# A change to a kernel

A Trainium2 kernel in Tile. Each change is traced through the code before it is run; then its result is given, and at the end why.

## The inputs

From the reference program:

~~~python
D_MODEL = 1024
BATCH = 1
SEQ = 512
DEPTH = 2
EPS = 1e-6
GM_WIDTH = 512
GM_GROUPS = 4
GM_GROUP_DIM = GM_WIDTH // GM_GROUPS
GM_CHUNK = 128
SSM_INNER = 1024
SSM_HEAD_DIM = 64
SSM_HEADS = SSM_INNER // SSM_HEAD_DIM
SSM_GROUPS = 2
SSM_STATE = 128
SSM_CONV = 4
SSM_CONV_DIM = SSM_INNER + 2 * SSM_GROUPS * SSM_STATE
SSM_CHUNK = 128
DA_HEADS = 4
DA_HEAD_DIM = 64
DA_V_DIM = 2 * DA_HEAD_DIM
DA_QK_WIDTH = DA_HEADS * 2 * DA_HEAD_DIM
DA_WIDTH = DA_HEADS * DA_V_DIM
ROPE_DIM = DA_HEAD_DIM // 4
ROPE_THETA = 500000.0
Q_BLOCK = 128
N_BRANCH = 3
IN_SIZES = (GM_WIDTH, GM_WIDTH, SSM_INNER, SSM_CONV_DIM, SSM_HEADS, DA_QK_WIDTH, DA_QK_WIDTH, DA_WIDTH, N_BRANCH * D_MODEL)
IN_DIM = sum(IN_SIZES)
FFN_DIM = 2816
FFN_CONV = 3
GROUP_WIDTH = D_MODEL // 2
D_MIX = 3 * GROUP_WIDTH
BLOCK = 128
RMS_EPS = 1e-6
NEG_INF = -1e30
MLA_HEADS = 8
MLA_NOPE_DIM = 64
MLA_ROPE_DIM = 32
MLA_QK_DIM = MLA_NOPE_DIM + MLA_ROPE_DIM
MLA_V_DIM = 64
MLA_Q_LORA = 256
MLA_KV_LORA = 128
def setup_inputs(seed=0):
    out = dict(first_inputs(seed))
    for name, value in second_inputs(seed + 1).items():
        if name != "x":
            out[name + "_2"] = value
    return out
def setup_inputs(seed=0):
    import zlib
    import numpy as np
    out = dict(_drawn_inputs(seed))
    spreads = {}
    factors = {'gm_v_norm_g': 3.641,
     'ssm_conv_b': 2.909,
     'da_lambda': 5.764,
     'ffn_conv_b': 2.833,
     'norm_g_2': 4.779,
     'mla_q_a_norm_2': 25.238,
     'mla_kv_a_norm_2': 27.442,
     'mla_q_norm_2': 24.798,
     'mla_k_norm_2': 25.443,
     'swa_q_norm_2': 39.779,
     'swa_k_norm_2': 39.856,
     'swa_sinks_2': 62.272}
    for name, (base, spread) in spreads.items():
        noise = np.random.default_rng([zlib.crc32(name.encode()), seed]).standard_normal(out[name].shape)
        drawn = base * np.exp(spread * noise) if base else spread * noise
        out[name] = jnp.asarray(drawn.astype(out[name].dtype))
    for name, factor in factors.items():
        out[name] = (out[name] * factor).astype(out[name].dtype)
    return out
~~~

## The kernel

This version passes the check below. Parts that the changes do not touch are left out, as marked.

~~~python
import heapq
import math
from contextlib import ExitStack
import numpy as np
import concourse.bass as bass
import concourse.tile as tile
from concourse import mybir
from concourse._compat import with_exitstack
F32 = mybir.dt.float32
F32R = mybir.dt.float32r
I32 = mybir.dt.int32
AF = mybir.ActivationFunctionType
ALU = mybir.AluOpType
AX = mybir.AxisListType
PSUM = bass.MemoryType.PSUM
P = 128
T = 512
NT = T // P
D = 1024
KD = D // P
EPS = 1e-6
NSLOT = 68
NPM = 4
GM = 512
SSM = 1024
NH = 16
HD = 64
FFN = 2816
KF = FFN // P
C_U, C_V, C_Z, C_XBC, C_DT, C_GATE = 0, 512, 1024, 2048, 3584, 5136
MH, MQ = 8, 96
MSCALE = MQ ** -0.5
# ... lines 33 to 42 left out
    def rope(inv):
        ang = (pos[:, None] * inv[None, :]).astype(f).astype(np.float64)
        c, s = np.cos(ang).astype(f), np.sin(ang).astype(f)
        r = np.stack([c, s, -s], axis=0).reshape(3, NT, P, inv.size)
        return np.ascontiguousarray(r.transpose(2, 1, 0, 3)).reshape(P, -1)
# ... lines 48 to 57 left out
def columns(v):
    return v.reshape(-1, P, *v.shape[1:]).swapaxes(0, 1).reshape(P, -1)
def rows(v):
    return np.broadcast_to(v.reshape(1, -1), (P, v.size))
PACK = {
# ... lines 63 to 75 left out
PACKED = {src for items in PACK.values() for _, src, _, _ in items}
def lay_out(inputs):
    data = {n: np.ascontiguousarray(inputs[n]) for n in _INS if n not in PACKED}
    for key, items in PACK.items():
        data[key] = np.ascontiguousarray(np.stack(
            [np.concatenate([f(inputs[src][l]) for _, src, f, _ in items], axis=1) for l in range(2)]))
    kvb = data["mla_w_kvb_2"]
    data["mla_w_kvb_2"] = np.ascontiguousarray(kvb.reshape(*kvb.shape[:2], 8, 2, 64).swapaxes(2, 3).reshape(kvb.shape))
    data.update(shape_consts())
    return data
class _Eng:
    def __init__(self, rec, key, real):
        self.rec, self.key, self.real = rec, key, real
    def __getattr__(self, name):
        return lambda *args, **kw: self.rec.record(self.key, self.real, name, args, kw)
class Op:
    __slots__ = ("seq", "prio", "eng", "fn", "cost", "lat", "bufs", "succ", "cnt", "ready", "start", "dma", "table")
class Order:
    HOP = 170.0
    TABLES = {AF.Gelu_apprx_tanh: 0, AF.Silu: 1, AF.Exp: 2}
    HOPS = {("pe", "act"): 197.0, ("pe", "dve"): 196.0, ("act", "dve"): 150.0, ("dve", "act"): 130.0,
            ("act", "pe"): 270.0, ("dve", "pe"): 285.0}
    FREED = {"pe": 197.0, "act": 270.0, "dve": 285.0}
    SAME = {"dve": 127.0, "act": 153.0}
    def __init__(self, nc):
        self.nc = nc
        self.ops, self.hist, self.caps, self.rows = [], {}, {}, {}
        self.bonus = 0
        self.tensor = _Eng(self, "pe", nc.tensor)
        self.vector = _Eng(self, "dve", nc.vector)
        self.scalar = _Eng(self, "act", nc.scalar)
        self.gpsimd = _Eng(self, "pool", nc.gpsimd)
        self.sync = _Eng(self, "sp", nc.sync)
    def note(self, ap, tag, cap, row):
        name = ap.tensor.name
        self.caps[name] = (tag, cap)
        self.rows[name] = row
        return ap
    def span(self, ap):
        row = self.rows[ap.tensor.name]
        lo = ap.offset % row
        return lo, lo + 1 + sum((n - 1) * abs(st) for st, n in list(ap.ap)[1:])
    @staticmethod
    def free(ap):
        n = 1
        for d in ap.shape[1:]:
            n *= d
        return n
    def cost(self, key, name, out, ins, kw):
# ... lines 125 to 128 left out
        if key == "pe":
# ... lines 130 to 133 left out
            return 2 * max(n / 1.2 + 2.5, 109.0)
        aps = sum(1 for k in ("scale", "bias", "scalar", "scalar1", "scalar2") if isinstance(kw.get(k), bass.AP))
        if key == "act":
            return 0.833 * n + (52 if psum else 93) + 93 * aps + (93 if kw.get("accum_out") is not None else 0)
# ... lines 138 to 142 left out
        fast = name in ("tensor_copy", "tensor_scalar", "tensor_scalar_mul", "tensor_scalar_add", "tensor_single_scalar")
        return (0.52 if fast and not psum and not two else 1.04) * n + 68 + 61 * min(aps, 1)
    def record(self, key, real, name, args, kw):
        after = kw.pop("after", None)
# ... lines 147 to 191 left out
    def hop(self, op, s, kind):
        if op.dma is not None:
            return self.HOP
        if op.eng == s.eng:
            return self.SAME.get(op.eng, 0.0) if kind else 0.0
        return self.HOPS.get((op.eng, s.eng), self.HOP)
# ... lines 198 to 331 left out
    KEEP = ("pe", "dve", "act", "pool", "sp")
    def issue(self, tc):
        edge = mybir.DependencyInfo(mybir.DependencyClass.NoSync, mybir.DependencyReason.DATA)
        last = {}
        for op in self.schedule():
            f, args, kw = op.fn
            ins = f(*args, **kw).ins
            if op.eng in self.KEEP and op.eng in last:
                tc.add_manual_dep(ins, last[op.eng], edge, reason="order")
            last[op.eng] = ins.name
class Kern:
    def __init__(self, ctx, tc, a):
# ... lines 344 to 346 left out
        self.cp = e(tc.tile_pool(name="cp", bufs=1))
        self.wp = e(tc.tile_pool(name="wp", bufs=1))
        self.heap = e(tc.tile_pool(name="heap", bufs=NSLOT))
        self.sp = e(tc.tile_pool(name="sp", bufs=1))
        self.dp = e(tc.tile_pool(name="dp", bufs=2, space=bass.MemoryType.DRAM))
        self.pm = e(tc.tile_pool(name="pm", bufs=NPM, space=PSUM))
        self.px = e(tc.tile_pool(name="px", bufs=8 - NPM, space=PSUM))
        self.n = 0
        w = a["cst"].shape[1]
        self.ident = self.tile(self.cp, [P, P], F32, "ident", "ident", 1)
# ... lines 357 to 359 left out
        self.cst = c = self.tile(self.cp, [P, w], F32, "cst", "cst", 1)
# ... lines 361 to 364 left out
        self.ones_r = self.tile(self.cp, [P, P], F32R, "ones_r", "ones_r", 1)
# ... lines 366 to 368 left out
    def tile(self, pool, shape, dt, name, tag, cap):
        self.n += 1
        t = pool.tile(shape, dt, name=f"{name}_{self.n}", tag=tag, bufs=cap)
        row = 1
        for d in shape[1:]:
            row *= d
        return self.nc.note(t, tag, cap, row)
    def slot(self, name, shape=None, dt=F32):
        return self.tile(self.heap, shape or [P, T], dt, name, "s", NSLOT)
    def small(self, name, n, dt=F32):
        if n <= 16:
            return self.tile(self.sp, [P, n], dt, name, "m16", 64)
        return self.tile(self.sp, [P, n], dt, name, "m64", 24)
    def param(self, name, n):
        return self.tile(self.cp, [P, n], F32, name, name, 1)
    def pmain(self):
        return self.tile(self.pm, [P, T], F32, "pm", "pm", NPM)
    def pmix(self):
        return self.tile(self.px, [P, T], F32, "px", "px", 8 - NPM)
    def pack(self, key, l, eng=None):
        items = PACK[key]
        t = self.param(key, sum(i[3] for i in items))
        (eng or self.nc.gpsimd).dma_start(out=t, in_=self.a[key][l])
        q, o = {}, 0
        for nm, _, _, n in items:
            q[nm] = t[:, o:o + n]
            o += n
        return q
# ... lines 397 to 410 left out
    def split(self, src, name, hi_eng="s"):
        nc = self.nc
        sh = [src.shape[0], src.shape[-1]]
        h = self.slot(name + "h", sh, F32R)
        l = self.slot(name + "l", sh, F32R)
        if hi_eng == "s":
            nc.scalar.copy(out=h, in_=src)
        else:
            nc.vector.tensor_copy(out=h, in_=src)
        nc.vector.tensor_sub(out=l, in0=src, in1=h.bitcast(F32))
        return h, l
    def split_scaled(self, src, scale, name):
        nc = self.nc
        h, l = self.slot(name + "h", dt=F32R), self.slot(name + "l", dt=F32R)
        nc.scalar.activation(out=h, in_=src, func=AF.Copy, scale=scale)
        nc.vector.scalar_tensor_tensor(out=l, in0=src, scalar=scale, in1=h.bitcast(F32), op0=ALU.mult, op1=ALU.subtract)
        return h, l
    def wload(self, w, k0, nk, cols, bonus=1000000):
# ... lines 429 to 431 left out
        wr = self.tile(self.wp, [P, nk, n], F32, "wr", "wr", 4)
# ... lines 433 to 437 left out
        wh = self.tile(self.wp, [P, nk, n], F32R, "wh", "wh", 3)
        wl = self.tile(self.wp, [P, nk, n], F32R, "wl", "wl", 3)
# ... lines 440 to 443 left out
    def mm3(self, ps, ah, al, bh, bl, first, last):
        mm = self.nc.tensor.matmul
        mm(ps, ah, bh, start=first, stop=False)
        mm(ps, ah, bl, start=False, stop=False)
        return mm(ps, al, bh, start=False, stop=last)
    def evict(self, f, j, ps):
        nc = self.nc
        keep, nc.bonus = nc.bonus, 1000000
        f(j, ps)
        nc.bonus = keep
    def fm(self, w, cols, xs, evict, pre=None):
        K = len(xs)
        nt = sum(c[1] for c in cols) // P
        ps = [self.pmix() if self.alt else self.pmain() for _ in range(nt)]
        for k0 in range(0, K, 2):
            wh, wl = self.wload(w, k0, 2, cols)
            for j in range(nt):
                s = slice(j * P, (j + 1) * P)
                for kk in range(2):
                    k = k0 + kk
                    op = self.mm3(ps[j], wh[:, kk, s], wl[:, kk, s], xs[k][0], xs[k][1], k == 0, k == K - 1)
                if k0 + 2 == K:
                    self.evict(evict, j, ps[j])
            if k0 == 0 and pre is not None:
                pre(op)
    def tm(self, w, c0, n, xs, evict, pre=None):
        K = len(xs)
        ps = [self.pmain() for _ in range(NT)]
        for k0 in range(0, K, 2):
            if self.early is not None:
                pair, self.early = [(wh[:, 0, :], wl[:, 0, :]) for wh, wl in self.early], None
            else:
                wh, wl = self.wload(w, k0, 2, [(c0, n)])
                pair = [(wh[:, kk, :], wl[:, kk, :]) for kk in range(2)]
            for t in range(NT):
                s = slice(t * P, (t + 1) * P)
                for kk in range(2):
                    k = k0 + kk
                    op = self.mm3(ps[t][:, :n], xs[k][0][:, s], xs[k][1][:, s], *pair[kk],
                                  k == 0, k == K - 1)
                if k0 + 2 == K:
                    self.evict(evict, t, ps[t])
            if k0 == 0 and pre is not None:
                pre(op)
    def sumsq(self, x):
        nc = self.nc
        if self.ssq is None:
            self.ssq = self.slot("ssq")
            nc.scalar.activation(out=self.ssq, in_=x, func=AF.Square)
        else:
            t = self.slot("sq")
            nc.scalar.activation(out=t, in_=x, func=AF.Square)
            nc.vector.tensor_add(out=self.ssq, in0=self.ssq, in1=t)
    def norm(self, x, gain, spill=True):
# ... lines 498 to 513 left out
        for part, first in ((rh, True), (rl, False)):
            dg = self.slot("dg", [P, NT, P], F32R)
            nc.vector.tensor_tensor(out=dg, in0=self.ident.unsqueeze(1).to_broadcast([P, NT, P]),
                                    in1=part.bitcast(F32).unsqueeze(2).to_broadcast([P, NT, P]), op=ALU.mult)
            nc.tensor.matmul(pb, self.ones_r, dg.rearrange("p t s -> p (t s)"), start=first, stop=not first)
        rb = self.slot("rb")
        nc.scalar.copy(out=rb, in_=pb)
        if spill:
            d = self.tile(self.dp, [P, KD, T], F32, "xd", "xd", 2)
# ... lines 523 to 525 left out
        def scaled():
            out = []
            for k in range(KD):
                h = self.slot("h")
                nc.vector.scalar_tensor_tensor(out=h, in0=x[k], scalar=gain[:, k:k + 1], in1=rb, op0=ALU.mult, op1=ALU.mult)
                out.append(self.split(h, "h"))
            return out
        return raw, r, rb, scaled
    def residual(self, w, xs):
        nc = self.nc
        new = [None] * KD
        for half in range(2):
            xr = []
            def pre(op, half=half, xr=xr):
                nc.bonus = 2000000
                for j in range(4):
                    x = self.slot("xr")
                    nc.sync.dma_start(out=x, in_=self.xd[:, half * 4 + j, :], after=op)
                    xr.append(x)
                nc.bonus = 0
            def f(j, ps, half=half, xr=xr):
                nc.vector.tensor_add(out=xr[j], in0=ps, in1=xr[j])
                self.sumsq(xr[j])
                new[half * 4 + j] = xr[j]
            self.fm(w, [(half * 512, 512)], xs, f, pre)
        return new
    def transpose_to(self, tiles, f0, fn=P):
        nc = self.nc
        ps = self.pmix()
        for t in range(NT):
            nc.tensor.transpose(ps[:fn, t * P:(t + 1) * P], tiles[t][:, f0:f0 + fn], self.ident)
        return ps
    def heads_evict(self, ps, nh, hd, gain, dst, ms, r=None, rs=None):
        nc = self.nc
        p3 = ps.rearrange("p (h d) -> p h d", d=hd)
        sq = self.slot("hsq", [P, nh * hd])
        nc.scalar.activation(out=sq, in_=ps, func=AF.Square, scale=hd ** -0.5 if rs is None else rs)
        nc.vector.tensor_reduce(out=ms, in_=sq.rearrange("p (h d) -> p h d", d=hd), axis=AX.X, op=ALU.add)
        g = gain.unsqueeze(1).to_broadcast([P, nh, hd])
        if r is None:
            nc.vector.tensor_tensor(out=dst, in0=p3, in1=g, op=ALU.mult)
        else:
            nc.vector.scalar_tensor_tensor(out=dst, in0=p3, scalar=r, in1=g, op0=ALU.mult, op1=ALU.mult)
    def rope(self, x, nh, half, tab, tok):
        nc = self.nc
        c, s, ns = (tab[:, tok, j, :] for j in range(3))
        x4 = x.rearrange("p h (c f) -> p h c f", c=2)
        A = self.slot("ra", [P, nh, 2, half])
        B = self.slot("rb", [P, nh, 2, half])
        nc.vector.tensor_tensor(out=A, in0=x4, in1=c.unsqueeze(1).unsqueeze(1).to_broadcast([P, nh, 2, half]), op=ALU.mult)
        nc.vector.tensor_tensor(out=B[:, :, 0, :], in0=x4[:, :, 1, :], in1=ns.unsqueeze(1).to_broadcast([P, nh, half]), op=ALU.mult)
        nc.vector.tensor_tensor(out=B[:, :, 1, :], in0=x4[:, :, 0, :], in1=s.unsqueeze(1).to_broadcast([P, nh, half]), op=ALU.mult)
        nc.vector.tensor_tensor(out=x4, in0=A, in1=B, op=ALU.add)
    def softmax_block(self, ps, bias, scale, init, mn, ssum, n):
        nc = self.nc
        p = self.slot("p", [P, n])
        nc.vector.tensor_tensor_reduce(out=p, in0=ps, in1=bias, scale=-scale, scalar=init,
                                       op0=ALU.add, op1=ALU.min, accum_out=mn)
        nc.scalar.activation(out=p, in_=p, func=AF.Exp, bias=mn, scale=-1.0, accum_out=ssum)
        return p
    def transpose_p(self, p, nb, eng):
        nc = self.nc
        ps = self.pmix()
        for b in range(nb):
            nc.tensor.transpose(ps[:, b * P:(b + 1) * P], p[:, b * P:(b + 1) * P], self.ident)
        pt = self.slot("pt", [P, nb * P])
        if eng == "s":
            nc.scalar.copy(out=pt, in_=ps[:, :nb * P])
        else:
            nc.vector.tensor_copy(out=pt, in_=ps[:, :nb * P])
        return pt
    def load_params1(self, l):
        nc = self.nc
        q = self.pn if l == 0 else self.pack("pn", l)
        q.update(self.pack("pa", l, nc.sync if l == 0 else None))
        q.update(self.pack("pb", l, nc.sync if l == 0 else None))
        lam_init = 0.8 - 0.6 * math.exp(-0.3 * l)
        d2 = self.small("d2", 2)
        tmp = self.slot("lamt", [P, 64])
        for j in range(2):
            nc.vector.scalar_tensor_tensor(out=tmp, in0=q["lam"][:, 128 * j:128 * j + 64], scalar=1.0,
                                           in1=q["lam"][:, 128 * j + 64:128 * j + 128],
                                           op0=ALU.mult, op1=ALU.mult, accum_out=d2[:, j:j + 1])
        nc.scalar.activation(out=d2, in_=d2, func=AF.Exp)
        q["nlam"] = self.param("nlam", 1)
        nc.vector.tensor_sub(out=q["nlam"], in0=d2[:, 1:2], in1=d2[:, 0:1])
        nc.vector.tensor_scalar_add(out=q["nlam"], in0=q["nlam"], scalar1=-lam_init)
        q["nega"] = self.param("nega", NH)
        nc.scalar.activation(out=q["nega"], in_=q["alog"], func=AF.Exp)
        nc.vector.tensor_scalar_mul(out=q["nega"], in0=q["nega"], scalar1=-1.0)
        q["slg2"] = self.param("slg2", 128)
        nc.vector.tensor_scalar_mul(out=q["slg2"], in0=q["slg"], scalar1=1.0 - lam_init)
        q["wt"] = self.param("wt", 512)
        nc.vector.tensor_tensor(out=q["wt"].rearrange("p (g t) -> p g t", g=4), in0=q["ws"].rearrange("p (g t) -> p g t", g=4),
                                in1=self.tri.unsqueeze(1).to_broadcast([P, 4, P]), op=ALU.mult)
        return q
    def gm_mix(self, q, u, v):
        nc = self.nc
        ms = self.small("gms", NT)
        for t in range(NT):
            sq = self.slot("gsq")
            nc.scalar.activation(out=sq, in_=v[t], func=AF.Square, scale=GM ** -0.5, accum_out=ms[:, t:t + 1])
        nc.vector.tensor_scalar_add(out=ms, in0=ms, scalar1=EPS)
        r = self.rsqrt(ms, NT)
        for t in range(NT):
            nc.vector.scalar_tensor_tensor(out=v[t], in0=v[t], scalar=r[:, t:t + 1], in1=q["vg"],
                                           op0=ALU.mult, op1=ALU.mult)
        y = []
        for g in range(4):
            s = slice(g * P, (g + 1) * P)
            ps = self.pmix()
            for t in range(NT):
                nc.tensor.matmul(ps[:, t * P:(t + 1) * P], v[t][:, s], q["wt"][:, s], start=True, stop=True)
            m = self.slot("gmm")
            nc.vector.tensor_tensor(out=m.rearrange("p (t s) -> p t s", t=NT), in0=ps.rearrange("p (t s) -> p t s", t=NT),
                                    in1=q["bs"][:, s].unsqueeze(1).to_broadcast([P, NT, P]), op=ALU.add)
            nc.vector.tensor_mul(out=u[g], in0=m, in1=u[g])
            y.append(u[g])
        return y
    def split_t(self, tiles, nf, name):
        return [self.split(self.transpose_to(tiles(f), (f % 4) * P), name) for f in range(nf)]
    def dt_prep(self, q, dtr):
        nc = self.nc
        n = NT * NH
        v = nc.vector
        x = self.small("dtx", n)
        v.tensor_tensor(out=x.rearrange("p (t h) -> p t h", t=NT), in0=dtr.rearrange("p (t h) -> p t h", t=NT),
                        in1=q["dtb"].unsqueeze(1).to_broadcast([P, NT, NH]), op=ALU.add)
        e = self.small("dte", n)
        nc.scalar.activation(out=e, in_=x, func=AF.Abs)
        nc.scalar.activation(out=e, in_=e, func=AF.Exp, scale=-1.0)
        d = self.small("dtd", n)
        v.tensor_scalar_add(out=d, in0=e, scalar1=2.0)
        v.reciprocal(out=d, in_=d)
        z = self.small("dtz", n)
        v.tensor_mul(out=z, in0=e, in1=d)
        z2 = self.small("dtz2", n)
        v.tensor_mul(out=z2, in0=z, in1=z)
        pl = self.small("dtp", n)
        ks = [1.0 / 17, 1.0 / 15, 1.0 / 13, 1.0 / 11, 1.0 / 9, 1.0 / 7, 1.0 / 5, 1.0 / 3]
        v.tensor_scalar_mul(out=pl, in0=z2, scalar1=ks[0])
        for kf in ks[1:]:
            v.scalar_tensor_tensor(out=pl, in0=pl, scalar=kf, in1=z2, op0=ALU.add, op1=ALU.mult)
        v.scalar_tensor_tensor(out=pl, in0=pl, scalar=1.0, in1=z, op0=ALU.add, op1=ALU.mult)
        v.tensor_scalar_max(out=x, in0=x, scalar1=0.0)
        dt = self.small("dt", n)
        v.scalar_tensor_tensor(out=dt, in0=pl, scalar=2.0, in1=x, op0=ALU.mult, op1=ALU.add)
        da = self.small("da", n)
        v.tensor_tensor(out=da.rearrange("p (t h) -> p t h", t=NT), in0=dt.rearrange("p (t h) -> p t h", t=NT),
                        in1=q["nega"].unsqueeze(1).to_broadcast([P, NT, NH]), op=ALU.mult)
        return dt, da
    def ssd(self, q, xbc, dtr):
        nc = self.nc
        dt, da = self.dt_prep(q, dtr)
        n = NT * NH
        ps = self.pmix()
        for j, m in enumerate((self.tri, self.strict, self.ones)):
            nc.tensor.matmul(ps[:, j * n:(j + 1) * n], m, da, start=True, stop=True)
        exs = self.slot("sex", [P, 3 * n])
        nc.scalar.activation(out=exs, in_=ps[:, 0:3 * n], func=AF.Exp)
        acum = self.small("acum", n)
        nc.vector.tensor_copy(out=acum, in_=ps[:, 0:n])
        pr = self.pmix()
        nc.tensor.transpose(pr[0:n, 0:P], acum, self.ident)
        arow = self.slot("arow", [P, P])
        nc.scalar.copy(out=arow[0:n, :], in_=pr[0:n, 0:P])
        ad = self.tile(self.dp, [n, P], F32, "ad", "ad", 2)
        nc.gpsimd.dma_start(out=ad, in_=arow[0:n, :])
        bt, ct = xbc[8:10], xbc[10:12]
        prev = [None, None]
        ys = []
        v8 = lambda ap: ap.rearrange("p (h d) -> p h d", d=HD)
        b8 = lambda ap: ap.unsqueeze(2).to_broadcast([P, 8, HD])
        for c in range(NT):
            cs = slice(c * P, (c + 1) * P)
            dtc = dt[:, c * NH:(c + 1) * NH]
            ex = lambda kind, h0, c=c: exs[:, kind * NT * NH + c * NH + h0:kind * NT * NH + c * NH + h0 + 8]
            ps = self.pmix()
            for g in range(2):
                nc.tensor.matmul(ps[:, g * P:(g + 1) * P], bt[g][:, cs], ct[g][:, cs], start=True, stop=True)
            cbm = self.slot("cbm", [P, 2, P])
            nc.vector.tensor_tensor(out=cbm, in0=ps[:, 0:256].rearrange("p (g t) -> p g t", g=2),
                                    in1=self.tri.unsqueeze(1).to_broadcast([P, 2, P]), op=ALU.mult)
            xs, xd, bk = [], [], None
            for hf in range(2):
                pt = self.pmix()
                for j in range(4):
                    nc.tensor.transpose(pt[:, j * P:(j + 1) * P], xbc[hf * 4 + j][:, cs], self.ident)
                x1 = self.slot("xs")
                nc.scalar.copy(out=x1, in_=pt)
                x2 = self.slot("xd")
                nc.vector.tensor_tensor(out=v8(x2), in0=v8(pt), in1=b8(dtc[:, hf * 8:hf * 8 + 8]), op=ALU.mult)
                xs.append(x1)
                xd.append(x2)
            if c < NT - 1:
                pt = self.pmix()
                for g in range(2):
                    nc.tensor.transpose(pt[:, g * P:(g + 1) * P], bt[g][:, cs], self.ident)
                bk = self.slot("bk", [P, 2, P])
                nc.scalar.copy(out=bk, in_=pt[:, 0:256])
            yh = []
            for hf in range(2):
                ms_ = []
                for hq in range(2):
                    h0 = c * NH + hf * 8 + hq * 4
                    m = self.slot("m", [P, 4, P])
                    nc.gpsimd.dma_start(out=m, in_=ad[h0:h0 + 4, :].rearrange("h t -> (h t)").partition_broadcast(P))
                    for hh in range(4):
                        nc.vector.tensor_scalar(out=m[:, hh, :], in0=m[:, hh, :], scalar1=acum[:, h0 + hh:h0 + hh + 1], scalar2=0.0,
                                                op0=ALU.subtract, op1=ALU.min)
                    nc.scalar.activation(out=m, in_=m, func=AF.Exp)
                    nc.vector.tensor_tensor(out=m, in0=m, in1=cbm[:, hf, :].unsqueeze(1).to_broadcast([P, 4, P]), op=ALU.mult)
                    ms_.append(m)
                pd = self.pmix()
                for hh in range(8):
                    nc.tensor.matmul(pd[:, hh * HD:(hh + 1) * HD], ms_[hh // 4][:, hh % 4, :], xd[hf][:, hh * HD:(hh + 1) * HD],
                                     start=True, stop=True)
                y = self.slot("y")
                nc.vector.tensor_tensor(out=v8(y), in0=v8(xs[hf]), in1=b8(q["dsk"][:, hf * 8:hf * 8 + 8]), op=ALU.mult)
                nc.vector.tensor_add(out=y, in0=y, in1=pd)
                if c > 0:
                    po = self.pmix()
                    nc.tensor.matmul(po, ct[hf][:, cs], prev[hf], start=True, stop=True)
                    yo = self.slot("yo")
                    nc.vector.tensor_tensor(out=v8(yo), in0=v8(po), in1=b8(ex(0, hf * 8)), op=ALU.mult)
                    nc.vector.tensor_add(out=y, in0=y, in1=yo)
                yh.append(y)
                if c < NT - 1:
                    xe = self.slot("xe")
                    nc.vector.tensor_tensor(out=v8(xe), in0=v8(xd[hf]), in1=b8(ex(1, hf * 8)), op=ALU.mult)
                    pst = self.pmix()
                    nc.tensor.matmul(pst, bk[:, hf, :], xe, start=True, stop=True)
                    np_ = self.slot("prev")
                    if c == 0:
                        nc.scalar.copy(out=np_, in_=pst)
                    else:
                        nc.vector.tensor_tensor(out=v8(np_), in0=v8(prev[hf]), in1=b8(ex(2, hf * 8)), op=ALU.mult)
                        nc.vector.tensor_add(out=np_, in0=np_, in1=pst)
                    prev[hf] = np_
            ys.append(yh)
        return ys
    def stack_k(self, ps, rows, name):
        nc = self.nc
        other = slice(64 - rows.start, 128 - rows.start)
        h, l = self.slot(name + "h", dt=F32R), self.slot(name + "l", dt=F32R)
        nc.scalar.copy(out=h[rows, :], in_=ps[rows, :])
        nc.vector.tensor_sub(out=l[rows, :], in0=ps[rows, :], in1=h[rows, :].bitcast(F32))
        nc.gpsimd.dma_start(out=h[other, :], in_=h[rows, :])
        nc.gpsimd.dma_start(out=l[other, :], in_=l[rows, :])
        return h, l
    def stack_q(self, ps, rows, name):
        nc = self.nc
        other = slice(64 - rows.start, 128 - rows.start)
        t = self.slot(name, dt=F32R)
        nc.scalar.copy(out=t[rows, :], in_=ps[rows, :])
        nc.vector.tensor_sub(out=t[other, :], in0=ps[rows, :], in1=t[rows, :].bitcast(F32))
        return t
    HALVES = (slice(0, 64), slice(64, 128))
    def scores(self, ps, q, k):
        nc = self.nc
        nc.tensor.matmul(ps, q, k[0], start=True, stop=False)
        nc.tensor.matmul(ps, q, k[1], start=False, stop=True)
    def qk_norm(self, raw, ms):
        nc = self.nc
        nc.vector.tensor_scalar_add(out=ms, in0=ms, scalar1=EPS)
        r = self.rsqrt(ms, NT * 8)
        for t in range(NT):
            r3 = raw[t].rearrange("p (h d) -> p h d", d=HD)
            nc.vector.tensor_tensor(out=r3, in0=r3,
                                    in1=r[:, t * 8:(t + 1) * 8].unsqueeze(2).to_broadcast([P, 8, HD]), op=ALU.mult)
            self.rope(r3[:, :, 0:16], 8, 8, self.rope1, t)
    def da_attn(self, q, qr, kr, v):
        nc = self.nc
        yc = [self.slot("yc") for _ in range(NT)]
        for h in range(4):
            hs = slice(h * P, (h + 1) * P)
            kt, qt = [[f(ps, rows, "qk") for rows in self.HALVES]
                      for f, ps in ((self.stack_k, self.transpose_to(kr, h * P)), (self.stack_q, self.transpose_to(qr, h * P)))]
            for i in range(NT):
                n = (i + 1) * P
                mn = self.small("mn", 2)
                ss = self.small("ss", 2)
                pr = []
                for m in range(2):
                    ps = self.pmix()
                    self.scores(ps[:, :n], qt[m][:, i * P:(i + 1) * P], [k[:, 0:n] for k in kt[m]])
                    pr.append(self.softmax_block(ps[:, :n], self.mask[:, T - n:], HD ** -0.5, 3.0e38,
                                                 mn[:, m:m + 1], ss[:, m:m + 1], n))
                rr = self.small("rr", 2)
                nc.vector.reciprocal(out=rr, in_=ss)
                cf = self.small("cf", 1)
                nc.vector.scalar_tensor_tensor(out=cf, in0=rr[:, 1:2], scalar=q["nlam"], in1=ss[:, 0:1],
                                               op0=ALU.mult, op1=ALU.mult)
                nc.vector.scalar_tensor_tensor(out=pr[0], in0=pr[1], scalar=cf, in1=pr[0], op0=ALU.mult, op1=ALU.add)
                pt = self.transpose_p(pr[0], i + 1, "s")
                po = self.pmix()
                for b in range(i + 1):
                    nc.tensor.matmul(po[:, 0:P], pt[:, b * P:(b + 1) * P], v[b][:, hs],
                                     start=(b == 0), stop=(b == i))
                nc.scalar.activation(out=yc[i][:, hs], in_=po[:, 0:P], func=AF.Copy, scale=rr[:, 0:1])
        for o in yc:
            ms = self.small("oms", 4)
            sq = self.slot("osq")
            nc.scalar.activation(out=sq, in_=o, func=AF.Square, scale=128 ** -0.5)
            nc.vector.tensor_reduce(out=ms, in_=sq.rearrange("p (h d) -> p h d", d=P), axis=AX.X, op=ALU.add)
            nc.vector.tensor_scalar_add(out=ms, in0=ms, scalar1=EPS)
            r = self.rsqrt(ms, 4)
            o3 = o.rearrange("p (h d) -> p h d", d=P)
            for h in range(4):
                nc.vector.scalar_tensor_tensor(out=o3[:, h, :], in0=o3[:, h, :], scalar=r[:, h:h + 1], in1=q["slg2"],
                                               op0=ALU.mult, op1=ALU.mult)
        return yc
    def layer1(self, l, x):
        nc, a = self.nc, self.a
        q = self.load_params1(l)
        w = a["w_in"][l]
        hg, r, rb, scaled = self.norm(x, q["ang"])
        u, v = [None] * NT, [None] * NT
        def ev_gelu(dst):
            def f(t, ps):
                dst[t] = self.slot("gel")
                nc.scalar.activation(out=dst[t], in_=ps, func=AF.Gelu_apprx_tanh, scale=r[:, t:t + 1])
            return f
        def ev_u(j, ps):
            u[j] = self.slot("gel")
            nc.vector.tensor_mul(out=u[j], in0=ps, in1=rb)
            nc.scalar.activation(out=u[j], in_=u[j], func=AF.Gelu_apprx_tanh)
        self.tm(w, C_V, 512, hg, ev_gelu(v))
        self.fm(w, [(C_U, 512)], hg, ev_u)
        h = scaled()
        u = self.gm_mix(q, u, v)
        xbc = [None] * 12
        def ev_xbc(j0):
            def f(j, ps):
                c = j0 + j
                acc = self.slot("xbc")
                nc.scalar.activation(out=acc, in_=ps, func=AF.Identity, bias=q["cb"][:, c:c + 1], scale=q["cw"][:, 4 * c + 3:4 * c + 4])
                for s in range(1, 4):
                    nc.vector.scalar_tensor_tensor(out=acc[:, s:], in0=ps[:, :T - s], scalar=q["cw"][:, 4 * c + 3 - s:4 * c + 4 - s],
                                                   in1=acc[:, s:], op0=ALU.mult, op1=ALU.add)
                nc.scalar.activation(out=acc, in_=acc, func=AF.Silu)
                xbc[c] = acc
            return f
        for j in range(3):
            self.fm(w, [(C_XBC + j * 512, 512)], h, ev_xbc(j * 4))
        qr, kr, vv = [[None] * NT for _ in range(3)]
        msq, msk = self.small("msq", NT * 8), self.small("msk", NT * 8)
        dtr = self.small("dtr", NT * NH)
        e3 = lambda ap: ap.rearrange("p (h d) -> p h d", d=HD)
        def ev0(t, ps):
            nc.scalar.copy(out=dtr[:, t * NH:(t + 1) * NH], in_=ps[:, 0:16])
            qr[t] = self.slot("qr")
            kr[t] = self.slot("kr")
            vv[t] = self.slot("vv")
            self.heads_evict(ps[:, 16:400], 6, HD, q["qg"], e3(qr[t][:, 0:384]), msq[:, t * 8:t * 8 + 6])
        def ev1(t, ps):
            self.heads_evict(ps[:, 0:128], 2, HD, q["qg"], e3(qr[t][:, 384:512]), msq[:, t * 8 + 6:t * 8 + 8])
            self.heads_evict(ps[:, 128:384], 4, HD, q["kg"], e3(kr[t][:, 0:256]), msk[:, t * 8:t * 8 + 4])
        def ev2(t, ps):
            self.heads_evict(ps[:, 0:256], 4, HD, q["kg"], e3(kr[t][:, 256:512]), msk[:, t * 8 + 4:t * 8 + 8])
            nc.scalar.copy(out=vv[t][:, 0:128], in_=ps[:, 256:384])
        def ev3(t, ps):
            nc.scalar.copy(out=vv[t][:, 128:512], in_=ps[:, 0:384])
        self.tm(w, C_DT, 400, h, ev0)
        ys = self.ssd(q, xbc, dtr)
        self.tm(w, C_DT + 400, 384, h, ev1)
        self.tm(w, C_DT + 784, 384, h, ev2)
        self.tm(w, C_DT + 1168, 384, h, ev3)
        self.qk_norm(qr, msq)
        self.qk_norm(kr, msk)
        yc = self.da_attn(q, qr, kr, vv)
        msz = self.small("msz", 2 * NT)
        def ev_z(hf):
            def f(t, ps):
                y = ys[t][hf]
                s = self.slot("zs")
                nc.scalar.activation(out=s, in_=ps, func=AF.Tanh, scale=0.5)
                nc.vector.scalar_tensor_tensor(out=s, in0=s, scalar=1.0, in1=ps, op0=ALU.add, op1=ALU.mult)
                nc.vector.scalar_tensor_tensor(out=y, in0=y, scalar=0.5, in1=s, op0=ALU.mult, op1=ALU.mult)
                nc.scalar.activation(out=s, in_=y, func=AF.Square, scale=SSM ** -0.5, accum_out=msz[:, hf * NT + t:hf * NT + t + 1])
            return f
        for hf in range(2):
            self.tm(w, C_Z + hf * 512, 512, h, ev_z(hf))
        ms = self.small("yms", NT)
        nc.vector.scalar_tensor_tensor(out=ms, in0=msz[:, 0:NT], scalar=EPS, in1=msz[:, NT:2 * NT], op0=ALU.add, op1=ALU.add)
        ry = self.rsqrt(ms, NT)
        for t in range(NT):
            for hf in range(2):
                y = ys[t][hf]
                nc.vector.scalar_tensor_tensor(out=y, in0=y, scalar=ry[:, t:t + 1], in1=q["sng"][:, hf * 512:(hf + 1) * 512],
                                               op0=ALU.mult, op1=ALU.mult)
        merged = [None] * KD
        def gates(i, hf, sg):
            def f(j, ps):
                s = self.slot("sg")
                nc.scalar.activation(out=s, in_=ps, func=AF.Tanh, scale=0.5)
                sg[hf * 4 + j] = s
            self.fm(w, [(C_GATE + i * 1024 + hf * 512, 512)], h, f)
        def branch(wb, hf, sg, ys, first):
            def f(j, ps):
                m = hf * 4 + j
                if first:
                    merged[m] = self.slot("mg")
                    nc.vector.scalar_tensor_tensor(out=merged[m], in0=sg[m], scalar=1.0, in1=ps, op0=ALU.add, op1=ALU.mult)
                else:
                    nc.vector.scalar_tensor_tensor(out=sg[m], in0=sg[m], scalar=1.0, in1=ps, op0=ALU.add, op1=ALU.mult)
                    nc.vector.tensor_add(out=merged[m], in0=merged[m], in1=sg[m])
            self.fm(wb, [(hf * 512, 512)], ys, f)
        sg = [None] * KD
        ya = [self.split(x, "ya") for x in u]
        for hf in range(2):
            gates(0, hf, sg)
            branch(a["w_branch_a"][l], hf, sg, ya, True)
        sg = [None] * KD
        gates(1, 0, sg)
        yb = self.split_t(lambda f: [ys[c][f // 4] for c in range(NT)], 8, "yb")
        gates(1, 1, sg)
        for hf in range(2):
            branch(a["w_branch_b"][l], hf, sg, yb, False)
        sg = [None] * KD
        gates(2, 0, sg)
        ycs = self.split_t(lambda f: yc, 4, "yc")
        gates(2, 1, sg)
        for hf in range(2):
            branch(a["w_branch_c"][l], hf, sg, ycs, False)
        mg = [self.split_scaled(merged[k], 0.5, "mg") for k in range(KD)]
        x = self.residual(a["w_out"][l], mg)
        hg, r, rb, scaled = self.norm(x, q["fng"])
        act = []
        w = a["ffn_w_up"][l]
        cur = hg
        for j0 in range(0, KF, 2):
            gt = [None, None]
            def f(j, ps, j0=j0, gt=gt, late=cur is hg):
                c = j0 + j if j < 2 else KF + j0 + j - 2
                if late:
                    t = self.slot("upl")
                    nc.vector.tensor_mul(out=t, in0=ps, in1=rb)
                    ps = t
                acc = self.slot("up")
                nc.scalar.activation(out=acc, in_=ps, func=AF.Identity, bias=q["fcb"][:, c:c + 1], scale=q["fcw"][:, 3 * c + 2:3 * c + 3])
                for s in range(1, 3):
                    nc.vector.scalar_tensor_tensor(out=acc[:, s:], in0=ps[:, :T - s], scalar=q["fcw"][:, 3 * c + 2 - s:3 * c + 3 - s],
                                                   in1=acc[:, s:], op0=ALU.mult, op1=ALU.add)
                if j < 2:
                    nc.scalar.activation(out=acc, in_=acc, func=AF.Silu)
                    gt[j] = acc
                else:
                    nc.vector.tensor_mul(out=acc, in0=acc, in1=gt[j - 2])
                    act.append(self.split(acc, "act"))
            self.alt = j0 % 4 == 2
            self.fm(w, [(j0 * P, 256), (FFN + j0 * P, 256)], cur, f)
            self.alt = False
            if cur is hg:
                cur = scaled()
        return self.residual(a["ffn_w_down"][l], act)
    def load_params2(self, l):
        a, nc = self.a, self.nc
        q = self.pack("pc", l, nc.sync if l == 0 else None)
        q["cwh"] = self.param("cwh", 12)
        nc.vector.tensor_scalar_mul(out=q["cwh"], in0=q["cw2"], scalar1=0.5)
        q["nsnk"] = self.param("nsnk", 8)
        nc.vector.tensor_scalar_mul(out=q["nsnk"], in0=q["snk"], scalar1=-1.0)
        q["sqg8"] = self.param("sqg8", HD)
        nc.vector.tensor_scalar_mul(out=q["sqg8"], in0=q["sqg"], scalar1=HD ** -0.5)
        q["ab"] = []
        return q
    def load_bias(self, q, op):
        for j in range(4):
            ab = self.slot("ab", [P, 2, 256])
            self.nc.gpsimd.dma_start(out=ab, in_=self.a["alibi"][:, j * 512:(j + 1) * 512].rearrange("p (h k) -> p h k", h=2), after=op)
            q["ab"].append(ab)
    def load_mla(self, q, l, op):
        def piece(w, k, c0, n):
            x = self.slot("mw", [P, n])
            self.nc.gpsimd.dma_start(out=x, in_=w[k * P:(k + 1) * P, c0:c0 + n], after=op)
            return self.split(x, "mw")
        kvb, qb = self.a["mla_w_kvb_2"][l], self.a["mla_w_qb_2"][l]
        q["kvb"] = [piece(kvb, 0, c * 512, 512) for c in range(2)]
        q["qb"] = [[piece(qb, k, hf * 384, 384) for k in range(2)] for hf in range(2)]
    def mla_proj(self, q, l, raw, msl):
# ... lines 1007 to 1029 left out
        for t in range(NT):
# ... lines 1031 to 1037 left out
            sq = self.slot("ksq")
            nc.scalar.activation(out=sq, in_=pk, func=AF.Square, scale=MQ ** -0.5)
            nc.vector.tensor_reduce(out=msk[:, t * 8:(t + 1) * 8], in_=sq.rearrange("p (h d) -> p h d", d=64), axis=AX.X, op=ALU.add)
            nc.vector.tensor_scalar(out=msk[:, t * 8:(t + 1) * 8], in0=msk[:, t * 8:(t + 1) * 8], scalar1=krs[:, t:t + 1],
                                    scalar2=EPS, op0=ALU.add, op1=ALU.add)
            for hf in range(2):
                k4 = self.slot("k4", [P, 4, MQ])
                nc.vector.tensor_tensor(out=k4[:, :, 0:64], in0=pk[:, hf * 256:(hf + 1) * 256].rearrange("p (h d) -> p h d", d=64),
                                        in1=q["mkg"][:, 0:64].unsqueeze(1).to_broadcast([P, 4, 64]), op=ALU.mult)
                nc.vector.tensor_copy(out=k4[:, :, 64:96], in_=krr[t][:, 0:1, :].to_broadcast([P, 4, 32]))
                kr[t][hf] = k4
        for hf in range(2):
# ... lines 1050 to 1060 left out
        for hf in range(2):
            for x, r, isq in ((kr, rk, False), (qr, rq, True)):
                for t in range(NT):
                    o = t * 8 + hf * 4
                    nc.vector.tensor_tensor(out=x[t][hf], in0=x[t][hf], in1=r[:, o:o + 4].unsqueeze(2).to_broadcast([P, 4, MQ]), op=ALU.mult)
                    if isq:
                        self.rope(x[t][hf][:, :, 64:96], 4, 16, self.rope2, t)
        return qr, kr, vv
    def mla_attn(self, q, qr, kr, vv, gs, rx):
# ... lines 1070 to 1072 left out
        for hf in range(2):
            parts, first = [], []
            for x in (qr, kr):
                first.append(self.slot("mqf"))
                parts.append([])
                for j in range(4):
                    ps = self.transpose_to([x[t][hf].rearrange("p h d -> p (h d)") for t in range(NT)], j * MQ, MQ)
                    nc.scalar.copy(out=first[-1][0:MQ, j * P:(j + 1) * P], in_=ps[0:MQ, 0:P])
                    hi, lo = self.slot("mqh", dt=F32R)[0:MQ, :], self.slot("mql", dt=F32R)[0:MQ, :]
                    nc.scalar.copy(out=hi, in_=ps[0:MQ, :])
                    nc.vector.tensor_sub(out=lo, in0=ps[0:MQ, :], in1=hi.bitcast(F32))
# ... lines 1084 to 1107 left out
    def finish_heads(self, o, ss, rx, gs):
        nc = self.nc
        rr = self.small("frr", 8)
        nc.vector.reciprocal(out=rr, in_=ss)
        nc.vector.tensor_scalar(out=rr, in0=rr, scalar1=rx, scalar2=0.5, op0=ALU.mult, op1=ALU.mult)
        o3 = o.rearrange("p (h d) -> p h d", d=64)
        nc.vector.tensor_tensor(out=o3, in0=o3, in1=rr.unsqueeze(2).to_broadcast([P, 8, 64]), op=ALU.mult)
        nc.vector.tensor_mul(out=o, in0=o, in1=gs)
    def swa_norm(self, q, sraw, sk, msq, msk):
# ... lines 1117 to 1122 left out
        for t in range(NT):
            s3 = sraw[t].rearrange("p (j s d) -> p s j d", s=2, d=HD)
            nc.vector.tensor_tensor(out=s3, in0=s3, in1=rq[:, t * 8:(t + 1) * 8].rearrange("p (s j) -> p s j", s=2).unsqueeze(3).to_broadcast([P, 2, 4, HD]), op=ALU.mult)
            k3 = sk[t][:, 0:128].rearrange("p (s d) -> p s d", d=HD)
            nc.vector.tensor_tensor(out=k3, in0=k3, in1=rk[:, t * 2:(t + 1) * 2].unsqueeze(2).to_broadcast([P, 2, HD]), op=ALU.mult)
        ps = self.transpose_to(sk, 0)
        kt = [self.stack_k(ps, rows, "skt") for rows in self.HALVES]
# ... lines 1130 to 1133 left out
    def swa_attn(self, q, qt, kt, sk, gs, rx):
        nc = self.nc
        y = []
        for i in range(NT):
# ... lines 1138 to 1173 left out
            nc.vector.tensor_add(out=e, in0=q["snk"], in1=mn)
            nc.scalar.activation(out=e, in_=e, func=AF.Exp)
            nc.vector.tensor_add(out=ss, in0=ss, in1=e)
            self.finish_heads(o, ss, rx[:, i:i + 1], gs[i])
            y.append(o)
        return y
    def layer2(self, l, x, out=None):
# ... lines 1181 to 1189 left out
        def ev_a(t, ps):
            raw[t] = self.slot("lraw", [P, 416])
            sq = self.slot("lsq", [P, 384])
            nc.vector.tensor_scalar(out=raw[t], in0=ps[:, 0:416], scalar1=r[:, t:t + 1], scalar2=None, op0=ALU.mult)
            nc.scalar.activation(out=sq[:, 0:256], in_=raw[t][:, 0:256], func=AF.Square, scale=1.0 / 16, accum_out=msl[:, 2 * t:2 * t + 1])
            nc.scalar.activation(out=sq[:, 256:384], in_=raw[t][:, 256:384], func=AF.Square, scale=128 ** -0.5, accum_out=msl[:, 2 * t + 1:2 * t + 2])
        self.tm(w, C2_A, 416, hg, ev_a, lambda op: self.load_mla(q, l, op))
        mqt, mkt, mv = self.mla_proj(q, l, raw, msl)
# ... lines 1198 to 1200 left out
        def ev_s0(t, ps):
            sraw[t] = self.slot("sraw")
            d4 = sraw[t].rearrange("p (j s d) -> p s j d", s=2, d=HD)
            rt, r8t = r[:, t:t + 1], r8[:, t:t + 1]
            self.heads_evict(ps[:, 0:256], 4, HD, q["sqg8"], d4[:, 0, :, :], msq[:, t * 8:t * 8 + 4], rt, r8t)
            self.heads_evict(ps[:, 256:384], 2, HD, q["sqg8"], d4[:, 1, 0:2, :], msq[:, t * 8 + 4:t * 8 + 6], rt, r8t)
        def ev_s1(t, ps):
            sk[t] = self.slot("sk", [P, 256])
            d4 = sraw[t].rearrange("p (j s d) -> p s j d", s=2, d=HD)
            rt, r8t = r[:, t:t + 1], r8[:, t:t + 1]
            self.heads_evict(ps[:, 0:128], 2, HD, q["sqg8"], d4[:, 1, 2:4, :], msq[:, t * 8 + 6:t * 8 + 8], rt, r8t)
            self.heads_evict(ps[:, 128:256], 2, HD, q["skg"], e3(sk[t][:, 0:128]), msk[:, t * 2:t * 2 + 2], rt, r8t)
            nc.scalar.activation(out=sk[t][:, 128:256], in_=ps[:, 256:384], func=AF.Copy, scale=rt)
        self.tm(w, C2_S, 384, hg, ev_s0, lambda op: self.load_bias(q, op))
        self.tm(w, C2_S + 384, 384, hg, ev_s1)
        sqt, skt = self.swa_norm(q, sraw, sk, msq, msk)
        def ev_gate(dst):
            def f(t, ps):
                s = self.slot("gs")
                nc.scalar.activation(out=s, in_=ps, func=AF.Tanh, scale=r2[:, t:t + 1])
                nc.vector.scalar_tensor_tensor(out=s, in0=s, scalar=1.0, in1=ps, op0=ALU.add, op1=ALU.mult)
                dst[t] = s
            return f
# ... lines 1224 to 1232 left out
        def ev_ch(j, ps):
            u[j] = self.slot("cu")
            nc.scalar.copy(out=u[j], in_=ps)
        def ev_cc(j, ps):
            nc.vector.tensor_tensor(out=u[j], in0=ps, in1=u[j], op=ALU.mult)
            nc.vector.tensor_mul(out=u[j], in0=u[j], in1=rb2)
            yc[j] = self.slot("cy")
            cw = lambda s: q["cwh"][:, 4 * s + j:4 * s + j + 1]
            nc.scalar.activation(out=yc[j], in_=u[j], func=AF.Copy, scale=cw(2))
            for s in range(1, 3):
                nc.vector.scalar_tensor_tensor(out=yc[j][:, s:], in0=u[j][:, :T - s], scalar=cw(2 - s),
                                               in1=yc[j][:, s:], op0=ALU.mult, op1=ALU.add)
        def ev_cb(j, ps):
            nc.vector.tensor_tensor(out=yc[j], in0=ps, in1=yc[j], op=ALU.mult)
            nc.vector.tensor_mul(out=yc[j], in0=yc[j], in1=rb)
        ysp = [None] * 12
        def ev_gc(j, ps):
            z, t = self.slot("gcz"), self.slot("gct")
            nc.vector.tensor_mul(out=z, in0=ps, in1=rb)
            nc.scalar.activation(out=t, in_=z, func=AF.Tanh, scale=0.5)
            nc.vector.scalar_tensor_tensor(out=t, in0=t, scalar=1.0, in1=z, op0=ALU.add, op1=ALU.mult)
            nc.vector.tensor_tensor(out=yc[j], in0=yc[j], in1=t, op=ALU.mult)
            ysp[4 + j] = self.split(yc[j], "yv")
        for c0, ev in ((C2_CH, ev_ch), (C2_CC, ev_cc), (C2_CB, ev_cb), (C2_GC, ev_gc)):
            self.fm(w, [(c0, 512)], hg, ev)
        ysp[8:12] = self.split_t(lambda f: yswa, 4, "ys")
        ysp[0:4] = self.split_t(lambda f: ymla, 4, "ym")
        order = [4, 5, 6, 7, 0, 1, 2, 3, 8, 9, 10, 11]
# ... lines 1261 to 1264 left out
        for hf in range(2):
            xt = []
            def pre(op, hf=hf, xt=xt):
                xr = [self.slot("xr") for _ in range(4)]
                for j in range(4):
                    nc.sync.dma_start(out=xr[j], in_=self.xd[:, hf * 4 + j, :], after=op)
                for t in range(NT):
                    ps = self.pmix()
                    for j in range(4):
                        nc.tensor.transpose(ps[:, j * P:(j + 1) * P], xr[j][:, t * P:(t + 1) * P], self.ident)
                    s = self.slot("xt")
                    nc.scalar.copy(out=s, in_=ps)
                    xt.append(s)
            def f(t, ps, hf=hf, xt=xt):
                nc.vector.tensor_add(out=xt[t], in0=ps, in1=xt[t])
                nc.sync.dma_start(out=out[t * P:(t + 1) * P, hf * 512:(hf + 1) * 512], in_=xt[t])
# ... lines 1281 to 1286 left out
        for hf in range(2):
# ... lines 1288 to 1311 left out
    def __init__(self, w, order):
        self.w, self.order = w, order
    def __getitem__(self, idx):
        r, c = idx
        k = self.order[r.start // P]
        return self.w[k * P:k * P + (r.stop - r.start), c]
# ... lines 1318 to 1333 left out
_INS = ['x', 'attn_norm_g', 'w_in', 'gm_v_norm_g', 'gm_w_s', 'gm_b_s', 'ssm_conv_w', 'ssm_conv_b', 'ssm_dt_bias',
# ... lines 1335 to 1338 left out
_OUTS = [((1, 512, 1024), 'float32')]
def kernel(**inputs):
# ... lines 1341 to 1348 left out
    for name, arr in data.items():
        arrays[f"in_{name}_dram"] = arr
        args.append(nc.dram_tensor(f"in_{name}_dram", arr.shape, _mybir.dt.from_np(arr.dtype), kind="ExternalInput").ap())
    shape, dtype = _OUTS[0]
    out = nc.dram_tensor("out_0_dram", shape, _mybir.dt.from_np(_np.dtype(dtype)), kind="ExternalOutput").ap()
# ... lines 1354 to 1358 left out
~~~

## The check

Each version is built for the chip and then run in the instruction-level simulator with its race detector on. The run must end, and the outputs must be finite and agree with the reference within bounds. A version can fail by a data race, a semaphore race, a deadlock, NaN or inf, wrong values, a read of memory that it has not written, or a refusal by the build. The simulator fills memory that was never written with NaN and refuses most reads of bytes that still belong to an earlier tile. Tile gives a tile its slot at its first write; tiles of one tag take their slots in the order in which the code first writes them, while other ready work may be reordered; a deadlock over slots is found when the kernel is built. The race detector takes semaphore waits and drains, with what follows from them, as order. Queue order serves between TensorE's matmuls and transposes, except in the row-tile case below; on another engine it does not order a compute instruction's write after an earlier compute instruction's read, whatever the distance. It also counts as data races, when nothing orders them, two engines on one PSUM bank and 32-partition quadrant, reads included; two matmuls from different row tiles of one tiling mode into one bank and quadrant; and two Pool instructions in which different Q7 cores both read or both write the same 16 partitions, the cores being counted from each operand's start partition. A wait on an engine's compute instruction covers its earlier compute instructions. Most reads of SBUF or PSUM bytes last written under another tensor's name are refused, padding included.

## Change 1, to the kernel above

~~~diff
--- before.py
+++ after.py
@@ -674,7 +674,7 @@
         v.tensor_tensor(out=da.rearrange("p (t h) -> p t h", t=NT), in0=dt.rearrange("p (t h) -> p t h", t=NT),
                         in1=q["nega"].unsqueeze(1).to_broadcast([P, NT, NH]), op=ALU.mult)
         return dt, da
-    def ssd(self, q, xbc, dtr):
+    def decays(self, q, dtr):
         nc = self.nc
         dt, da = self.dt_prep(q, dtr)
         n = NT * NH
@@ -689,8 +689,14 @@
         nc.tensor.transpose(pr[0:n, 0:P], acum, self.ident)
         arow = self.slot("arow", [P, P])
         nc.scalar.copy(out=arow[0:n, :], in_=pr[0:n, 0:P])
+        ncum = self.small("ncum", n)
+        nc.vector.tensor_scalar_mul(out=ncum, in0=acum, scalar1=-1.0)
         ad = self.tile(self.dp, [n, P], F32, "ad", "ad", 2)
         nc.gpsimd.dma_start(out=ad, in_=arow[0:n, :])
+        return dt, exs, ncum, ad
+    def ssd(self, q, xbc, dec):
+        nc = self.nc
+        dt, exs, ncum, ad = dec
         bt, ct = xbc[8:10], xbc[10:12]
         prev = [None, None]
         ys = []
@@ -731,10 +737,9 @@
                     m = self.slot("m", [P, 4, P])
                     nc.gpsimd.dma_start(out=m, in_=ad[h0:h0 + 4, :].rearrange("h t -> (h t)").partition_broadcast(P))
                     for hh in range(4):
-                        nc.vector.tensor_scalar(out=m[:, hh, :], in0=m[:, hh, :], scalar1=acum[:, h0 + hh:h0 + hh + 1], scalar2=0.0,
-                                                op0=ALU.subtract, op1=ALU.min)
-                    nc.scalar.activation(out=m, in_=m, func=AF.Exp)
-                    nc.vector.tensor_tensor(out=m, in0=m, in1=cbm[:, hf, :].unsqueeze(1).to_broadcast([P, 4, P]), op=ALU.mult)
+                        nc.scalar.activation(out=m[:, hh, :], in_=m[:, hh, :], func=AF.Exp, bias=ncum[:, h0 + hh:h0 + hh + 1])
+                    nc.vector.scalar_tensor_tensor(out=m, in0=m, scalar=1.0, in1=cbm[:, hf, :].unsqueeze(1).to_broadcast([P, 4, P]),
+                                                   op0=ALU.min, op1=ALU.mult)
                     ms_.append(m)
                 pd = self.pmix()
                 for hh in range(8):
@@ -866,8 +871,7 @@
                 nc.scalar.activation(out=acc, in_=acc, func=AF.Silu)
                 xbc[c] = acc
             return f
-        for j in range(3):
-            self.fm(w, [(C_XBC + j * 512, 512)], h, ev_xbc(j * 4))
+        self.fm(w, [(C_XBC, 512)], h, ev_xbc(0))
         qr, kr, vv = [[None] * NT for _ in range(3)]
         msq, msk = self.small("msq", NT * 8), self.small("msk", NT * 8)
         dtr = self.small("dtr", NT * NH)
@@ -887,7 +891,10 @@
         def ev3(t, ps):
             nc.scalar.copy(out=vv[t][:, 128:512], in_=ps[:, 0:384])
         self.tm(w, C_DT, 400, h, ev0)
-        ys = self.ssd(q, xbc, dtr)
+        dec = self.decays(q, dtr)
+        for j in range(1, 3):
+            self.fm(w, [(C_XBC + j * 512, 512)], h, ev_xbc(j * 4))
+        ys = self.ssd(q, xbc, dec)
         self.tm(w, C_DT + 400, 384, h, ev1)
         self.tm(w, C_DT + 784, 384, h, ev2)
         self.tm(w, C_DT + 1168, 384, h, ev3)
~~~

### Trace

**Step 1. The hunks.**
- Hunk 1 renames the head of `ssd` to `decays(self, q, dtr)`; its body is the old opening.
- Hunk 2 adds `ncum`, a `[P, 64]` tile of tag `m64` (24 buffers), written as `acum` times -1. `decays` returns `dt, exs, ncum, ad`; `ssd` now takes `dec`.
- Hunk 3 replaces four VectorE subtract-and-min instructions, one Exp over `m` and one masked multiply by four Exp activations with a `bias` column, then one `scalar_tensor_tensor` of min 1.0 and multiply by `cbm`.
- Hunk 4 cuts the xbc loop before `ev0` to its first pass, columns 2048 to 2559.
- Hunk 5 runs `decays` after `tm(w, C_DT, 400, ...)`, then xbc passes j = 1 and 2, then `ssd`.

**Step 2. Names across the split.** `decays` uses `n`, `pr`, `arow` and `acum` locally. `ssd` uses `dt`, `exs`, `ad` and `ncum`, all unpacked from `dec` in the returned order. Does anything below still read `acum`, `da` or `n`? The one old use of `acum` in the loop was `scalar1=acum[...]`, which is gone. `ex` uses `NT * NH` and `exs`. `bt, ct = xbc[8:10], xbc[10:12]` stays in `ssd`. No name is left dangling.

**Step 3. Are all twelve `xbc` entries set before use?** `fm(..., ev_xbc(0))` fills c = 0..3. The later loop has j = 1, columns 2560..3071, `ev_xbc(4)`, c = 4..7; and j = 2, columns 3072..3583, `ev_xbc(8)`, c = 8..11. `C_DT` is 3584, so the range is complete. `ssd` slices the list after both passes, so it sees tiles and not `None`. `decays` takes no `xbc`.

**Step 4. Is `dtr` complete when `decays` reads it?** `ev0` writes `dtr[:, t*16:(t+1)*16]` for t = 0, 1, 2, 3, giving columns 0..15 through 48..63, all 64. The call to `decays` follows the whole `tm`. `dt_prep` therefore reads written bytes, and Tile draws the dependency from ScalarE to VectorE.

**Step 5. Indices of `ncum`.** For c = 0, hf = 0, hq = 0, `h0` = 0 and the columns are 0..3. For c = 2, hf = 1, hq = 0, `h0` = 32 + 8 = 40, columns 40..43. For c = 3, hf = 1, hq = 1, `h0` = 48 + 8 + 4 = 60, columns 60..63. The row DMA reads `ad[h0:h0+4]`, with the same four indices, so each slice `m[:, hh, :]` meets its own column. `tensor_scalar_mul` writes all 64 columns from `acum`, itself written from `ps[:, 0:n]` on all 128 partitions.

**Step 6. Operand rules.** The activation has in and out `[128, 128]` in SBUF, fp32, and bias `[128, 1]`. The Trainium skill's ScalarE page states `func(scale * in + bias)` with per-partition pointer operands, so this is exp(A_t - A_s). The `scalar_tensor_tensor` has an immediate scalar, `in0` and `out` of `[P, 4, P]`, and `in1` broadcast to `[P, 4, P]`; the removed `tensor_tensor` took the same broadcast shape. Both SBUF inputs start at partition 0, so quadrants agree. In-place use has identical access patterns for `m` in and out.

**Step 7. Order of the new writes to `m`.** The DMA fills `m`; four ScalarE instructions each rewrite one disjoint 128-column slice; VectorE then reads all 512 columns. The removed block took its waits with it: DMA to VectorE, VectorE to ScalarE, ScalarE to VectorE. The new chain is DMA to ScalarE, then ScalarE to VectorE, then VectorE to TensorE. All go through tracked tiles, and Tile emits those waits. `ncum` is written by VectorE and read by ScalarE, also tracked. No unordered pair is left.

**Step 8. Does the missing clamp before Exp matter?** On partition s, column t, the argument is A_t - A_s. `nega` is negative and `dt` positive, so A falls with the token. For t ≥ s the argument is at most 0 apart from rounding. For t < s it is positive and grows with s - t. Over up to 127 steps it exceeds about 88 once the mean of dt times |A| exceeds about 0.7. The decay parameters' values are not in the printed code, so overflow to +inf in the masked half is possible.

What becomes of +inf? The next instruction has `op0=ALU.min` with `scalar=1.0`, and only then `op1=ALU.mult` by `cbm`. min(inf, 1) is 1, and 1 times the masked zero is 0; inf never meets zero. For t ≥ s the value is at most 1, and a rounding excess is cut to 1, matching the old exp(min(x, 0)). A NaN would need a non-finite argument: `arow` and `ncum` are finite sums. So the product is finite and equal to before. What remains is whether a transient infinity in `m` is itself refused; the stated check requires finite outputs, and its wording about NaN or inf leaves some doubt.

**Step 9. Small tiles.** In layer 1, tag `m64` holds `msq`, `msk`, `dtr`, `dtx`, `dte`, `dtd`, `dtz`, `dtz2`, `dtp`, `dt`, `da`, `acum`, then `ncum`: thirteen, within 24. `msz` has 8 columns and takes `m16`. `acum` now dies early, after the transpose and the negation, and `ncum` lives through `ssd` in its place. Long-lived count is unchanged. No cycle arises.

**Step 10. Heap slots.** Before `ssd` the live ones are `h` 16, `u` 4, `xbc` 12, `qr`, `kr`, `vv` 12, and now `exs` across two `fm` passes: 45, with `arow` briefly making 46. That is below 68. In `ssd` the live set is as before. First writes are recorded in the new code order: `xbc` 0..3, `qr`/`kr`/`vv`, `exs`, `arow`, `xbc` 4..11. None of the early ones waits on a later one, since `decays` needs only `dtr`, parameters and constants.

**Step 11. PSUM.** `decays` takes two `px` tiles, each evacuated by copies that depend on no later matmul. `fm` uses `pmain` since `alt` is false there. The three `start=True` matmuls write disjoint 64-column ranges, each whole in a single matmul, so cleared bits harm nothing.

**Step 12. Left-out code.** `schedule`, `can` and `record` decide the issue order; they are left out. Added kwargs (`bias` on Exp, immediate `scalar`) occur in printed passing calls to the same recorder.

**Step 13. Forecast.** Nothing unordered, unwritten or illegal was found. The riskiest new access is the unclamped Exp in the masked triangle; `op0=ALU.min` with 1.0 before `op1=ALU.mult` closes it for every output. The version is expected to pass, with infinity on the way as the main doubt.

Verdict before the run: it passes the check (chance of passing: 70 in 100).

### Result

The version produced NaN or inf.

~~~text
NonfiniteError: dt.float32@m_277_351_set:[[512, 128], [1, 128]]_acted has 2166 nonfinite elements, 13.22021484375%
~~~

## Trying a fix

Step 8 found the overflow and left open whether it is refused. It is: the message names the Exp output `m`, pattern `[[512, 128], [1, 128]]`, one `m[:, hh, :]` slice; 2166 of its 16384 elements are 13.22 percent. The bound must precede Exp.

~~~diff
--- before.py
+++ after.py
@@ -737,4 +737,6 @@
                     m = self.slot("m", [P, 4, P])
                     nc.gpsimd.dma_start(out=m, in_=ad[h0:h0 + 4, :].rearrange("h t -> (h t)").partition_broadcast(P))
+                    nc.vector.scalar_tensor_tensor(out=m, in0=ncum[:, h0:h0 + 4].unsqueeze(2).to_broadcast([P, 4, P]), scalar=-1.0, in1=m,
+                                                   op0=ALU.mult, op1=ALU.min)
                     for hh in range(4):
                         nc.scalar.activation(out=m[:, hh, :], in_=m[:, hh, :], func=AF.Exp, bias=ncum[:, h0 + hh:h0 + hh + 1])
~~~

The new instruction leaves min(A_s, A_t) in `m`, since `ncum` times -1 is exactly A_s. Adding the bias `ncum` then gives at most 0, so every Exp output is at most 1, and the unmasked values stay as they were. It needs no further tile; Tile orders DMA, VectorE, ScalarE, VectorE. The new risk is the broadcast `in0` in `scalar_tensor_tensor`; a later fault hidden by the stop is a smaller one. Chance of passing: 92 in 100.

The patched version passed the check.

The run confirms that a bound ahead of Exp clears the non-finite output and that the broadcast `in0` is accepted; the patched version was not run on a chip. It cures the fault. It gives up part of hunk 3: one VectorE instruction per `m` tile returns before Exp, where four stood. The later `op0=ALU.min` with 1.0 is now redundant.

## Why change 1 failed

The check refuses a non-finite result of an activation at the instruction that writes it, even where a later instruction would discard it; the run's message shows this. Before the change, `op0=ALU.subtract, op1=ALU.min` with `scalar2=0.0` held the argument at or below 0 ahead of Exp.

On a chip (not run), +inf would likely become 1 under min, then 0 under `cbm`, leaving outputs intact, so harm is unclear.

The trace in hindsight. Step 8 went wrong in its closure. It found that overflow in the masked half was possible, then leaned on "the stated check requires finite outputs" and left only "some doubt", though failure by NaN or inf is listed there without being tied to outputs. Step 13 repeated the closure while naming the risk as its main doubt.

Step 10 puts the first writes of `kr` and `vv` before that of `exs`. In the code, `ev0` only makes these tiles; `ev1` first writes `kr` and `ev2` first writes `vv`, both after `ssd`. Its count before `ssd` is therefore eight slots too high, an error on the safe side. Step 9's list of thirteen covers the printed lines alone: `rsqrt`, which `qk_norm` calls with `NT * 8` columns, is left out and may take further `m64` tiles. No second fault showed.

To carry over. When a clamp is moved from before an Exp to after it, work out the argument over the masked elements too, and count an infinity written on the way as a failure unless the check limits itself to outputs.
